# A change to a kernel

A Trainium2 kernel in Tile for eight cores. Each change is traced through the code before it is run; then its result is given, and at the end why.

## The inputs

From the reference program:

~~~python
D_MODEL = 2048
BATCH = 1
SEQ = 256
DEPTH = 1
CONV_CH = D_MODEL // 2
CONV_K = 31
HEAD_DIM = 128
HEADS_PER_GROUP = 4
DILATED_GROUPS = ((128, 1), (512, 4), (2048, 16))
N_GROUPS = len(DILATED_GROUPS)
N_ATTN_HEADS = HEADS_PER_GROUP * N_GROUPS
ATTN_WIDTH = N_ATTN_HEADS * HEAD_DIM
ATTN_OUT_WIDTH = HEADS_PER_GROUP * HEAD_DIM
BAND_BLOCK = 128
OFF_Q = 2 * CONV_CH
OFF_K = OFF_Q + ATTN_WIDTH
OFF_V = OFF_K + ATTN_WIDTH
OFF_G = OFF_V + ATTN_WIDTH
IN_COLS = OFF_G + 2 * D_MODEL
PEER_HEADS = 8
PEER_NKEYS = 128
PEER_EXPERTS = PEER_NKEYS * PEER_NKEYS
PEER_TOPK = 16
PEER_QDIM = 256
PEER_HALF = PEER_QDIM // 2
PEER_CHUNK = 128
EPS = 1e-6
kernel_name = "hybrid_conv_dilatedattn_peer_adaln"
_drawn_inputs = setup_float32
def setup_float32(seed: int = 0) -> dict:
    key = jax.random.key(0)
    ks = jax.random.split(key, 24)
    D, L = D_MODEL, DEPTH
    nrm = lambda k, shape, s: jax.random.normal(k, shape, jnp.float32) * s
    return {
        "x": nrm(ks[0], (BATCH, SEQ, D), 1.0),
        "c": nrm(ks[1], (BATCH, D), 1.0),
        "norm1_g": 1.0 + nrm(ks[2], (L, D), 0.02),
        "norm2_g": 1.0 + nrm(ks[3], (L, D), 0.02),
        "w_ada": nrm(ks[4], (L, D, 6 * D), 0.5 * D ** -0.5),
        "b_ada": nrm(ks[5], (L, 6 * D), 0.01),
        "w_in": nrm(ks[6], (L, D, IN_COLS), D ** -0.5),
        "conv_dw": nrm(ks[7], (L, CONV_K, CONV_CH), CONV_K ** -0.5),
        "conv_db": nrm(ks[8], (L, CONV_CH), 0.01),
        "conv_ln_g": 1.0 + nrm(ks[9], (L, CONV_CH), 0.02),
        "conv_ln_b": nrm(ks[10], (L, CONV_CH), 0.01),
        "w_conv_out": nrm(ks[11], (L, CONV_CH, D), CONV_CH ** -0.5),
        "b_conv_out": nrm(ks[12], (L, D), 0.01),
        "q_norm_g": 1.0 + nrm(ks[13], (L, N_ATTN_HEADS, HEAD_DIM), 0.02),
        "k_norm_g": 1.0 + nrm(ks[14], (L, N_ATTN_HEADS, HEAD_DIM), 0.02),
        "w_attn_o": nrm(ks[15], (L, ATTN_OUT_WIDTH, D), ATTN_OUT_WIDTH ** -0.5),
        "w_out": nrm(ks[16], (L, D, D), D ** -0.5),
        "peer_w_q": nrm(ks[17], (L, D, PEER_HEADS * PEER_QDIM), D ** -0.5),
        "peer_sub_keys": nrm(ks[18], (L, PEER_HEADS, 2, PEER_NKEYS, PEER_HALF), PEER_HALF ** -0.5),
        "peer_w_up": nrm(ks[19], (L, PEER_EXPERTS, D), D ** -0.5),
        "peer_w_down": nrm(ks[20], (L, PEER_EXPERTS, D), PEER_HEADS ** -0.5),
    }
def setup_float32(seed=0):
    import zlib
    import numpy as np
    out = dict(_drawn_inputs(seed))
    spreads = {}
    factors = {'norm1_g': 8.0,
     'norm2_g': 22.509,
     'b_ada': 6.273,
     'conv_db': 35.296,
     'conv_ln_g': 25.219,
     'conv_ln_b': 52.955,
     'b_conv_out': 37.258,
     'q_norm_g': 8.0,
     'k_norm_g': 8.0}
    for name, (base, spread) in spreads.items():
        noise = np.random.default_rng([zlib.crc32(name.encode()), seed]).standard_normal(out[name].shape)
        drawn = base * np.exp(spread * noise) if base else spread * noise
        out[name] = __import__('jax').numpy.asarray(drawn.astype(out[name].dtype))
    for name, factor in factors.items():
        out[name] = (out[name] * factor).astype(out[name].dtype)
    return out
def setup_inputs():
    return {k: jnp.asarray(v).astype(jnp.bfloat16) for k, v in setup_float32(0).items()}
~~~

## The kernel

This version passes the check below. Parts that the changes do not touch are left out, as marked.

~~~python
import contextlib
import concourse.bass as bass
from concourse import mybir
from concourse.masks import make_identity
G8 = [list(range(8))]
E8 = ("core_a", "core_b", "hbm")
F32 = mybir.dt.float32
F16 = mybir.dt.float16
BF = mybir.dt.bfloat16
I32 = mybir.dt.int32
U32 = mybir.dt.uint32
A = mybir.ActivationFunctionType
O = mybir.AluOpType
AX = mybir.AxisListType
EPS = 1e-6
DEPTH = 4
OFF_Q, OFF_K, OFF_V, OFF_G = 2048, 3584, 5120, 6656
def input_shard_spec():
    return {
        "norm2_g": (None, E8),
        "conv_dw": (None, None, E8),
        "conv_db": (None, E8),
# ... lines 23 to 32 left out
    }
def exchange(tc, items):
    with tc.collective(replica_groups=G8, shared_outs=[it[0] for it in items], sems=len(items)) as cc:
        incs = []
        for sem, (o, i, kind, pat) in zip(cc.sems, items):
            incs.append(cc.remote_dma_broadcast_einops(o, i, remote_sem=sem, **{kind: pat}))
        return [cc.wait_inc(sem, inc, acquire=[it[0]]) for sem, inc, it in zip(cc.sems, incs, items)]
def kernel(tc, ins, outs):
    nc = tc.nc
    ET = mybir.EngineType
    with tc.manual_schedule(engines={ET.PE, ET.DVE, ET.Activation, ET.SP}):
        _body(tc, ins, outs)
def _body(tc, ins, outs):
    nc = tc.nc
    V, S, P, T = nc.vector, nc.scalar, nc.gpsimd, nc.tensor
    flight, holds = [], []
    def behind(i, other, why):
        tc.add_manual_dep(i.ins, other.ins.name, mybir.DependencyInfo(mybir.DependencyClass.Sync, mybir.DependencyReason.DATA), reason=why)
    depth = [DEPTH]
    def load(out, in_):
        i = nc.sync.dma_start(out=out, in_=in_)
        if len(flight) >= depth[0]:
            behind(i, flight[-depth[0]], "load depth")
        while holds:
            behind(i, holds.pop(), "exchange first")
        flight.append(i)
    def rsqrt(o, x_, tmp, n):
        V.tensor_single_scalar(tmp[:, 0:n].bitcast(I32), x_.bitcast(I32), 1, op=O.arith_shift_right)
        V.tensor_scalar(o.bitcast(I32), tmp[:, 0:n].bitcast(I32), -1.0, 1597463007.0, op0=O.mult, op1=O.add)
        for _ in range(2):
            V.tensor_tensor(tmp[:, 0:n], o, o, op=O.mult)
            V.scalar_tensor_tensor(tmp[:, 0:n], tmp[:, 0:n], -0.5, x_, op0=O.mult, op1=O.mult)
            V.scalar_tensor_tensor(o, tmp[:, 0:n], 1.5, o, op0=O.add, op1=O.mult)
    out = outs[0]
    with contextlib.ExitStack() as es:
        cst = es.enter_context(tc.sbuf_pool(name="cst", bufs=1))
        big = es.enter_context(tc.sbuf_pool(name="big", bufs=1))
        upp = es.enter_context(tc.sbuf_pool(name="upp", bufs=1))
        act = es.enter_context(tc.sbuf_pool(name="act", bufs=1))
        sm = es.enter_context(tc.sbuf_pool(name="sm", bufs=1))
        ps = es.enter_context(tc.psum_pool(name="ps", bufs=1))
        K = 1024
        def pa(name, bufs=4):
            return ps.tile([128, 512], F32, name=name, tag="a", bufs=bufs)
        def ptr(name, dt=F16):
            return ps.tile([128, 1024], dt, name=name, tag="t", bufs=2)
        def pss(name, shape=(128, 512), dt=F32):
            return ps.tile(list(shape), dt, name=name, tag="s", bufs=2)
        cT = cst.tile([128, 16], BF, name="cT")
        nc.sync.dma_start(out=cT[:], in_=ins["c"][0].rearrange("(p j) -> p j", p=128))
        xv = ins["x"][0].rearrange("(a p) d -> p a d", p=128)
        x = act.tile([128, 2, 2048], BF, name="x", offset=0)
        for a_ in range(2):
            for h in range(2):
                nc.scalar.dma_start(out=x[:, a_, h * 1024:(h + 1) * 1024], in_=xv[:, a_, h * 1024:(h + 1) * 1024])
        vecB = cst.tile([34, 128], BF, name="vecB")
        nc.scalar.dma_start(out=vecB[0:31, :], in_=ins["conv_dw"][0])
        nc.scalar.dma_start(out=vecB[31:32, :], in_=ins["conv_db"][:, :])
        nc.scalar.dma_start(out=vecB[32:33, :], in_=ins["conv_ln_g"][:, :])
        nc.scalar.dma_start(out=vecB[33:34, :], in_=ins["conv_ln_b"][:, :])
        wada = ins["w_ada"][0].rearrange("(p j) n -> p j n", p=128)
        ada = [upp.tile([128, 16, 256], BF, name=f"ada{c}", offset=c * 8 * K) for c in range(5)]
        def load_ada(c):
            for h in range(4):
                load(ada[c][:, h * 4:h * 4 + 4], wada[:, h * 4:h * 4 + 4, bass.ds(pid * 256 + c * 2048, 256)])
        wao = big.tile([128, 4, 256], BF, name="wao", offset=60 * K)
        load(wao[:], ins["w_attn_o"][0].rearrange("(r p) n -> p r n", p=128))
        sdma = nc.sync.dma_start
        pid = nc.partition_id()
        vecA = cst.tile([16, 128], BF, name="vecA")
        sdma(out=vecA[:], in_=ins["norm1_g"][0].rearrange("(j p) -> j p", p=128))
        bad = cst.tile([6, 256], BF, name="bad")
        sdma(out=bad[:], in_=ins["b_ada"][0].rearrange("(ch f) -> ch f", ch=6)[:, bass.ds(pid * 256, 256)])
        load_ada(0)
        load_ada(1)
        unit = nc.snap(pid % 6) if hasattr(nc, "snap") else pid % 6
        par = pid % 2
        grp = unit // 2
        win = ins["w_in"][0].rearrange("(k p) n -> p k n", p=128)
        def load_w(dst, col, w=256, step=4):
            for h in range(0, 16, step):
                load(dst[:, h:h + step], win[:, h:h + step, bass.ds(col, w)])
        wg = big.tile([128, 2, 16, 128], BF, name="wg", offset=0)
        wqk = big.tile([128, 16, 512], BF, name="wqk", offset=8 * K)
        wv = big.tile([128, 16, 256], BF, name="wv", offset=24 * K)
        wgt = big.tile([128, 2, 16, 256], BF, name="wgt", offset=32 * K)
# ... lines 119 to 123 left out
        vecC = cst.tile([8, 128], BF, name="vecC")
        sdma(out=vecC[0:2, :], in_=ins["norm2_g"][0].rearrange("(j p) -> j p", p=128))
        sdma(out=vecC[2:4, :], in_=ins["b_conv_out"][0].rearrange("(j p) -> j p", p=128))
        sdma(out=vecC[4:6, :], in_=ins["q_norm_g"][0, bass.ds(unit * 2, 2), :])
        sdma(out=vecC[6:8, :], in_=ins["k_norm_g"][0, bass.ds(unit * 2, 2), :])
        skey = sm.tile([128, 2, 128], BF, name="skey")
        sdma(out=skey[:], in_=ins["peer_sub_keys"][0, 0].rearrange("a n e -> n a e"))
# ... lines 131 to 133 left out
        wco = big.tile([128, 8, 256], BF, name="wco", offset=56 * K)
        for h in range(2):
            load(wco[:, h * 4:h * 4 + 4], ins["w_conv_out"][0].rearrange("(r p) n -> p r n", p=128)[:, h * 4:h * 4 + 4])
        xo = sm.tile([128, 2, 256], BF, name="xo")
        sdma(out=xo[:], in_=xv[:, :, bass.ds(pid * 256, 256)])
# ... lines 139 to 141 left out
        id32 = cst.tile([128, 128], F32, name="id32")
        make_identity(nc, id32[:])
        iota = cst.tile([128, 128], F16, name="iota")
        P.iota(iota[:], pattern=[[1, 128]], base=0, channel_multiplier=0, allow_small_or_imprecise_dtypes=True)
        dist = act.tile([128, 512], I32, name="dist", offset=24 * K)
        P.iota(dist[:].rearrange("p (a b) -> p a b", a=2), pattern=[[128, 2], [-1, 256]], base=0, channel_multiplier=1)
        id16 = cst.tile([128, 128], F16, name="id16")
        V.tensor_copy(id16[:], id32[:])
        idb = cst.tile([128, 128], BF, name="idb")
        V.tensor_copy(idb[:], id32[:])
        ones = cst.tile([128, 128], F32, name="ones")
        V.memset(ones[:], 1.0)
        wrm = cst.tile([128, 512], BF, name="wrm")
        V.memset(wrm[:], 0.5)
        def warm(n, pool=pa):
            pw = pool("pw")
            for _ in range(n):
                T.matmul(pw[:], idb[:], wrm[:], start=True, stop=True)
        u = sm.tile([128, 286], F16, name="u")
        V.memset(u[:, 0:30], 0.0)
        th = sm.tile([128, 16], F32, name="th")
        S.activation(th[:], cT[:], A.Tanh, scale=0.5)
        sc_ = sm.tile([128, 16], F32, name="sc_")
        V.scalar_tensor_tensor(sc_[:], th[:], 1.0, cT[:], op0=O.add, op1=O.mult)
        sil = cst.tile([128, 16, 2], F16, name="sil")
        V.tensor_scalar(sil[:, :, 0], sc_[:], 0.5, None, op0=O.mult)
        V.scalar_tensor_tensor(sil[:, :, 1], sc_[:], 0.5, sil[:, :, 0], op0=O.mult, op1=O.subtract)
        xss = sm.tile([128, 2, 2], F32, name="xss")
        xn = act.tile([128, 2, 2048], F16, name="xn", offset=8 * K)
        xsc = act.tile([128, 2, 1024], F32, name="xsc", offset=16 * K)
        for a_ in range(2):
# ... lines 173 to 175 left out
        xr = sm.tile([128, 2], F32, name="xr")
        xs1 = sm.tile([128, 2], F32, name="xs1")
        rtmp = sm.tile([128, 8], F32, name="rtmp")
# ... lines 179 to 181 left out
        for a_ in range(2):
# ... lines 183 to 185 left out
        for ct in range(2):
            T.transpose(vpa[:, 64 + 6 * ct:70 + 6 * ct], bad[:, ct * 128:(ct + 1) * 128], idb[0:6, 0:6])
        vTA = cst.tile([128, 28], F32, name="vTA")
# ... lines 189 to 192 left out
        mod = cst.tile([128, 6, 2], F32, name="mod")
        def gemv(chs, name, between=None):
            n = len(chs)
            gp = pss(name)
# ... lines 197 to 213 left out
        vT = cst.tile([128, 42], F32, name="vT")
        V.tensor_copy(vT[:, 0:34], vps[:, 0:34])
        lnh = cst.tile([128, 2], F32, name="lnh")
        V.tensor_scalar(lnh[:], vT[:, 32:34], 0.5, None, op0=O.mult)
        dg = upp.tile([128, 31, 128], BF, name="dg", offset=48 * K)
        def taps(k0, k1):
            for k in range(k0, k1):
                V.tensor_scalar(dg[:, k, :], idb[:], vT[:, k:k + 1], 0.5, op0=O.mult, op1=O.mult)
        taps(0, 12)
        xT = []
        for q in range(4):
            pt = ps.tile([128, 4, 256], F16, name=f"xT{q}", tag="a", bufs=4)
# ... lines 226 to 230 left out
        m1r = sm.tile([128, 8, 4], F32, name="m1r")
        exchange(tc, [(m1r[:], mod[:, 0:2, :].rearrange("p a b -> p (a b)"), "repeat", "R p f -> S p R f")])
        a1 = sm.tile([128, 16], F32, name="a1")
# ... lines 234 to 236 left out
        hT = act.tile([128, 16, 256], F16, name="hT", offset=16 * K)
# ... lines 238 to 244 left out
        qss = sm.tile([128, 2, 4], F32, name="qss")
        qn = upp.tile([128, 2, 512], F16, name="qn", offset=56 * K)
        vv = sm.tile([128, 2, 256], F16, name="vv")
        sq_ = sm.tile([128, 2, 128], F32, name="sq_")
        qr = sm.tile([128, 2, 4], F32, name="qr")
        pqk = [pa("pqk0"), None]
        def qk(a_, n0, n1):
            for n in range(n0, n1):
                k = korder[n]
                T.matmul(pqk[a_][:], hT[:, k, a_ * 128:(a_ + 1) * 128], wqk[:, k, :], start=(n == 0), stop=(n == 15))
        def qksq(a_):
            for i in range(4):
                S.activation(sq_[:, i % 2, :], pqk[a_][:, i * 128:(i + 1) * 128], A.Square, accum_out=qss[:, a_, i:i + 1])
# ... lines 258 to 263 left out
        msk = act.tile([128, 3, 512], F32, name="msk", offset=26 * K)
        dtmp = act.tile([128, 512], I32, name="dtmp", offset=32 * K)
# ... lines 266 to 271 left out
        bias = upp.tile([128, 2, 256], F32, name="bias", offset=62 * K)
# ... lines 273 to 284 left out
        for i in range(2):
            for n, k in enumerate(korder):
                T.matmul(pg[:, i * 256:(i + 1) * 256], wg[:, i, k, :], hT[:, k, :], start=(n == 0), stop=(n == 15))
        pv = pa("pv")
        def vproj(a_):
            for k in range(16):
                T.matmul(pv[:, a_ * 256:(a_ + 1) * 256], hT[:, k, a_ * 128:(a_ + 1) * 128], wv[:, k, :], start=(k == 0), stop=(k == 15))
        tg = sm.tile([128, 256], F32, name="tg")
        S.activation(tg[:], pg[:, 256:512], A.Tanh, scale=0.5)
# ... lines 294 to 296 left out
        qkg = cst.tile([128, 2], F32, name="qkg")
        V.scalar_tensor_tensor(qkg[:], vT[:, 38:40], 128.0 ** -0.5, vT[:, 40:42], op0=O.mult, op1=O.mult)
        qkT = act.tile([128, 4, 256], F16, name="qkT", offset=32 * K)
        ptq = [ptr("ptq0"), ptr("ptq1")]
        for a_ in range(2):
            for i in range(4):
                T.transpose(ptq[i // 2][:, i % 2 * 256 + a_ * 128:i % 2 * 256 + (a_ + 1) * 128], qn[:, a_, i * 128:(i + 1) * 128], id16[:])
        vproj(0)
# ... lines 305 to 308 left out
        md = sm.tile([128, 8], F32, name="md")
        mdv = md[:].rearrange("p (a j t) -> p a j t", a=2, j=2)
        nm = sm.tile([128, 4], F32, name="nm")
        sb_ = act.tile([128, 4, 256], F32, name="sb_", offset=28 * K)
        pr = upp.tile([128, 4, 256], F16, name="pr", offset=58 * K)
        prT = upp.tile([128, 4, 256], F16, name="prT", offset=60 * K)
        def score(ix):
            a_, j = ix // 2, ix % 2
            p_ = pss(f"psc{ix}")
            T.matmul(p_[:, 0:256], qkT[:, j, a_ * 128:(a_ + 1) * 128], qkT[:, 2 + j, :], start=True, stop=True)
            V.tensor_tensor(sb_[:, ix, :], p_[:, 0:256], bias[:, a_, :], op=O.add)
            V.reduce_max(mdv[:, a_, j, 0:1], sb_[:, ix, :], axis=AX.X)
            V.tensor_scalar(nm[:, ix:ix + 1], mdv[:, a_, j, 0:1], -1.0, None, op0=O.mult)
            S.activation(pr[:, ix, :], sb_[:, ix, :], A.Exp, bias=nm[:, ix:ix + 1], accum_out=mdv[:, a_, j, 1:2])
        def probT(ix):
            a_ = ix // 2
            pt = ptr(f"ptp{ix}")
            for kk in range(a_ + 1):
                T.transpose(pt[:, kk * 128:(kk + 1) * 128], pr[:, ix, kk * 128:(kk + 1) * 128], id16[:])
            S.copy(prT[:, ix, 0:(a_ + 1) * 128], pt[:, 0:(a_ + 1) * 128])
        def attnv(ix):
            a_, j = ix // 2, ix % 2
            for kk in range(a_ + 1):
                T.matmul(po[:, ix * 128:(ix + 1) * 128], prT[:, ix, kk * 128:(kk + 1) * 128], vv[:, kk, j * 128:(j + 1) * 128],
                         start=(kk == 0), stop=(kk == a_))
        tgt = act.tile([128, 4, 256], F32, name="tgt", offset=24 * K)
        pgt = [pa("pgt0"), None]
        def gate(i, ct, k0=0, k1=16):
            for k in range(k0, k1):
                T.matmul(pgt[i][:, ct * 256:(ct + 1) * 256], wgt[:, i, k, ct * 128:(ct + 1) * 128], hT[:, k, :],
                         start=(k == 0), stop=(k == 15))
        pc = pa("pc")
        def conv(k0, k1):
            for k in range(k0, k1):
                T.matmul(pc[:, 0:256], dg[:, k, :], u[:, k:k + 256], start=(k == 0), stop=(k == 30))
        score(0)
        score(1)
        conv(0, 31)
        cv = big.tile([128, 2, 256], F32, name="cv", offset=0)
# ... lines 348 to 353 left out
        vproj(1)
        mdr = sm.tile([128, 8, 8], F32, name="mdr")
        exchange(tc, [(mdr[:], md[:], "repeat", "R p f -> S p R f")])
        pst = pss("pst", (1, 512))
        T.matmul(pst[:], ones[:, 0:1], cv[:].rearrange("p a b -> p (a b)"), start=True, stop=True)
        cst_s = big.tile([1, 512], F32, name="cst_s", offset=2 * K)
        V.tensor_copy(cst_s[:], pst[:])
        str_ = big.tile([8, 512], F32, name="str_", offset=4 * K)
        exchange(tc, [(str_[:], cst_s[:], "repeat", "R p f -> S (R p) f")])
        S.copy(vv[:].rearrange("p a b -> p (a b)"), pv[:])
        probT(2)
        probT(3)
        gate(0, 0)
        po = pa("po")
        for ix in range(4):
            attnv(ix)
        pls = pss("pls")
        for a_ in range(2):
            for t_ in range(2):
                T.matmul(pls[:, a_ * 2 + t_:a_ * 2 + t_ + 1], str_[:, t_ * 256 + a_ * 128:t_ * 256 + (a_ + 1) * 128], ones[0:8, 0:1],
                         start=True, stop=True)
        gate(0, 1)
        m6 = mdr[:, 0:6, :].rearrange("p (g b) (c t) -> p g b c t", b=2, t=2)
        M = sm.tile([128, 2, 4], F32, name="M")
        V.tensor_tensor(M[:], m6[:, 0, :, :, 0], m6[:, 1, :, :, 0], op=O.max)
        V.tensor_tensor(M[:], M[:], m6[:, 2, :, :, 0], op=O.max)
        ex = sm.tile([128, 3, 2, 4], F32, name="ex")
# ... lines 381 to 383 left out
        zs = sm.tile([128, 3, 2, 4], F32, name="zs")
        for g in range(3):
            V.tensor_tensor(zs[:, g], ex[:, g], m6[:, g, :, :, 1], op=O.mult)
        zz = sm.tile([128, 2, 4], F32, name="zz")
# ... lines 388 to 390 left out
        fo = sm.tile([128, 4], F32, name="fo")
        V.tensor_tensor(fo[:], ex[:].rearrange("p g b c -> p (g b) c")[:, bass.ds(unit, 1), :].rearrange("p a c -> p (a c)"),
                        zz[:, bass.ds(par, 1), :].rearrange("p a c -> p (a c)"), op=O.mult)
        st = sm.tile([128, 2, 2], F32, name="st")
        V.tensor_scalar(st[:].rearrange("p a b -> p (a b)"), pls[:, 0:4], 1.0 / 1024, None, op0=O.mult)
        m2 = sm.tile([128, 2], F32, name="m2")
# ... lines 397 to 399 left out
        lnr = sm.tile([128, 4], F32, name="lnr")
        rsqrt(lnr[:, 0:2], m2[:], rtmp, 2)
        V.tensor_tensor(lnr[:, 2:4], lnr[:, 0:2], st[:, :, 0], op=O.mult)
        of = sm.tile([128, 4, 128], F16, name="of")
# ... lines 404 to 412 left out
        oT = sm.tile([128, 512], F16, name="oT")
        S.copy(oT[:], pot[:, 0:512])
        orr = act.tile([128, 8, 512], F16, name="orr", offset=8 * K)
        exchange(tc, [(orr[:], oT[:], "repeat", "R p f -> S p R f")])
        S.activation(tgt[:, 0:2, :].rearrange("p a b -> p (a b)"), pgt[0][:], A.Tanh, scale=0.5)
        ln1 = big.tile([128, 256], F32, name="ln1", offset=6 * K)
# ... lines 419 to 421 left out
        ln2 = big.tile([128, 256], F32, name="ln2", offset=7 * K)
        S.activation(ln2[:], ln1[:], A.Tanh)
        uf = sm.tile([128, 256], F16, name="uf")
        V.scalar_tensor_tensor(uf[:], ln2[:], 1.0, ln1[:], op0=O.add, op1=O.mult)
        ur = act.tile([128, 8, 256], F16, name="ur", offset=0)
        arrived = exchange(tc, [(ur[:], uf[:], "repeat", "R p f -> S p R f")])
        pgt[1] = pa("pgt1")
        gate(1, 0)
        gate(1, 1)
        osum = sm.tile([128, 2, 512], F16, name="osum")
# ... lines 432 to 434 left out
        S.activation(tgt[:, 2:4, :].rearrange("p a b -> p (a b)"), pgt[1][:], A.Tanh, scale=0.5)
        wo = big.tile([128, 16, 256], BF, name="wo", offset=48 * K)
# ... lines 437 to 439 left out
        wq = sm.tile([128, 16, 256], BF, name="wq", tag="wq")
# ... lines 441 to 443 left out
        def load_up(q):
            off = (8, 16, 24, 32, 40, 0, 56, 48)[q] * K
            if q in PEQ:
                t = big.tile([128, 2, 2048], BF, name=f"upr{q}", offset=off)
                raw.append(t)
                for i in range(2):
                    for h in range(2):
                        e = q * 2 + i
                        load(t[:, i, h * 1024:(h + 1) * 1024], ins["peer_w_up"][0, e * 128:(e + 1) * 128, h * 1024:(h + 1) * 1024])
                return
            t = big.tile([128, 8, 512], BF, name=f"upr{q}", offset=off)
            raw.append(t)
            for b in range(4):
                load(t[b * 32:(b + 1) * 32], ins["peer_w_up"][0, q * 256:(q + 1) * 256, b * 512:(b + 1) * 512].rearrange("(g e) f -> e g f", g=8))
        upT = []
        PEQ = ()
        def up_turn():
            e = len(upT)
            if e // 2 in PEQ:
                t = upp.tile([128, 16, 128], BF, name=f"upT{e}", offset=e * 4 * K)
                for h in range(2):
                    pt = ptr(f"ptu{e}_{h}", BF)
                    for k in range(8):
                        T.transpose(pt[:, k * 128:(k + 1) * 128], raw[e // 2][:, e % 2, h * 8 + k:2048:16], idb[:])
                    S.copy(t[:, h * 8:h * 8 + 8, :].rearrange("p a b -> p (a b)"), pt[:])
                upT.append([t[:, k, :] for k in range(16)])
                return
            t = upp.tile([128, 8, 4, 32], I32, name=f"upT{e}", offset=e * 4 * K)
            src = raw[e // 2][:, (e % 2) * 4:(e % 2) * 4 + 4, :].rearrange("p g f -> p (g f)").bitcast(I32)
            V.transpose(t[:].rearrange("p c g e -> p g c e"), src.rearrange("p (g i c) -> p g c i", g=4, i=32))
            v = t[:].rearrange("p c g e -> p (c g e)").bitcast(BF).rearrange("p (c n s) -> p c s n", c=8, s=2)
            upT.append([v[:, k // 2, k % 2, :] for k in range(16)])
        mg = sm.tile([128, 2, 256], F16, name="mg")
        yc = act.tile([128, 512], F32, name="yc", offset=4 * K)
        ya = act.tile([128, 512], F32, name="ya", offset=6 * K)
        pya = pa("pya")
        for ct in range(2):
# ... lines 481 to 486 left out
        for ct in range(2):
# ... lines 488 to 493 left out
        mr = act.tile([128, 2, 8, 256], F16, name="mr", offset=16 * K)
        arrived = exchange(tc, [(mr[:, ct], mg[:, ct, :], "repeat", "R p f -> S p R f") for ct in range(2)])
# ... lines 496 to 499 left out
        modr = sm.tile([128, 2, 256], F32, name="modr")
        v2 = sm.tile([128, 2, 2], F32, name="v2")
        V.scalar_tensor_tensor(v2[:, 1], mod[:, 4, :], 1.0, vT[:, 34:36], op0=O.add, op1=O.mult)
        V.tensor_scalar(v2[:, 0], mod[:, 2, :], 0.5, None, op0=O.mult)
        vh = sm.tile([128, 2, 2, 2], F16, name="vh")
        V.tensor_copy(vh[:, 0], v2[:])
        V.tensor_tensor(vh[:, 1], v2[:], vh[:, 0], op=O.subtract)
        pmb = pss("pmb")
        for i in range(2):
            for ct in range(2):
                for l in range(2):
                    T.matmul(pmb[:, (i * 2 + ct) * 128:(i * 2 + ct + 1) * 128], vh[:, l, i, ct:ct + 1].to_broadcast([128, 128]), id16[:],
                             start=(l == 0), stop=(l == 1))
        S.copy(modr[:].rearrange("p a b -> p (a b)"), pmb[:])
        ptm = [pa("ptm0"), pa("ptm1")]
        x1 = sm.tile([128, 2, 256], F32, name="x1")
        xq = act.tile([128, 2, 256], F32, name="xq", offset=10 * K)
        xa = sm.tile([128, 2, 256], F16, name="xa")
        ss = sm.tile([128, 2], F32, name="ss")
        x1q = act.tile([128, 2, 256], F32, name="x1q", offset=6 * K)
        ga2 = act.tile([128, 256], F32, name="ga2", offset=28 * K)
        xoa = act.tile([128, 2, 256], F32, name="xoa", offset=29 * K)
        V.tensor_tensor(ga2[:], modr[:, 0, :], modr[:, 1, :], op=O.mult)
        V.tensor_tensor(xoa[:], xo[:], modr[:, 1, :].unsqueeze(1).to_broadcast([128, 2, 256]), op=O.mult)
        for a_ in range(2):
            for i, k in enumerate([0, 2, 4, 6, 8, 10, 12, 14, 1, 3, 5, 7, 9, 11, 13, 15]):
                T.matmul(ptm[a_][:, 0:256], mr[:, k % 2, k // 2, a_ * 128:(a_ + 1) * 128], wo[:, k, :], start=(i == 0), stop=(i == 15))
        psh = pss("psh")
        for ct in range(2):
            T.matmul(psh[0:1, ct * 128:(ct + 1) * 128], mod[:, 3, ct:ct + 1], id32[:], start=True, stop=True)
        shr = sm.tile([1, 256], F32, name="shr")
        S.copy(shr[:], psh[0:1, 0:256])
        ga2 = act.tile([128, 256], F32, name="ga2", offset=28 * K)
        xoa = act.tile([128, 2, 256], F32, name="xoa", offset=29 * K)
        V.tensor_tensor(ga2[:], modr[:, 0, :], modr[:, 1, :], op=O.mult)
        V.tensor_tensor(xoa[:], xo[:], modr[:, 1, :].unsqueeze(1).to_broadcast([128, 2, 256]), op=O.mult)
        xaT = act.tile([16, 2, 16, 128], F16, name="xaT", offset=8 * K)
        pxt = []
        def xa_half(a_):
            V.tensor_tensor(xq[:, a_, :], ptm[a_][:, 0:256], ga2[:], op=O.mult)
            V.tensor_tensor(xa[:, a_, :], xq[:, a_, :], xoa[:, a_, :], op=O.add)
            t = [ps.tile([128, 8, 128], F16, name=f"pxt{a_}{h}", tag="ta"[a_], bufs=(2, 4)[a_]) for h in range(2)]
            for k in range(16):
                T.transpose(t[k // 8][0:16, k % 8, :], xa[:, a_, k:256:16], id16[:])
            pxt.append(t)
        def x1_half(a_):
            V.tensor_tensor(x1[:, a_, :], ptm[a_][:, 0:256], modr[:, 0, :], op=O.mult)
            V.tensor_tensor(x1[:, a_, :], x1[:, a_, :], xo[:, a_, :], op=O.add)
            S.activation(x1q[:, a_, :], x1[:, a_, :], A.Square, accum_out=ss[:, a_:a_ + 1])
        def xaT_half(a_):
            V.tensor_copy(xaT[:, a_, 0:8, :], pxt[a_][0][0:16])
            S.copy(xaT[:, a_, 8:16, :], pxt[a_][1][0:16])
        xa_half(0)
        x1_half(0)
        xa_half(1)
        xaT_half(0)
        x1_half(1)
        xaT_half(1)
        for k in range(16):
            T.matmul(psh[0:16, 256 + k:257 + k], shr[:, k:256:16], ones[0:1, 0:1], start=True, stop=True)
        sh16 = sm.tile([16, 16], F16, name="sh16")
        S.copy(sh16[:], psh[0:16, 256:272])
        ssr = sm.tile([128, 8, 2], F32, name="ssr")
        sh2r = sm.tile([128, 16], F16, name="sh2r")
        xr2 = act.tile([128, 2, 16, 128], F16, name="xr2", offset=0)
        items = [(xr2[:, a_].rearrange("p k t -> p (k t)"), xaT[:, a_].rearrange("p k t -> p (k t)"), "repeat", "R p f -> S (R p) f")
                 for a_ in range(2)]
        items.insert(1, (ssr[:], ss[:], "repeat", "R p f -> S p R f"))
        arrived = exchange(tc, items + [(sh2r[:], sh16[:], "repeat", "R p f -> S (R p) f")])
        skT = cst.tile([128, 2, 128], BF, name="skT")
        skp = ptr("skp", BF)
        for a_ in range(2):
            T.transpose(skp[:, a_ * 128:(a_ + 1) * 128], skey[:, a_, :], idb[:])
        S.copy(skT[:].rearrange("p a b -> p (a b)"), skp[:, 0:256])
        warm(10)
        st2 = sm.tile([128, 2], F32, name="st2")
        V.reduce_sum(st2[:], ssr[:].rearrange("p r a -> p a r"), axis=AX.X)
        r2 = sm.tile([128, 2], F32, name="r2")
        V.tensor_scalar(st2[:], st2[:], 1.0 / 2048, EPS, op0=O.mult, op1=O.add)
        rsqrt(r2[:], st2[:], rtmp, 2)
        up_turn()
        pnb = pss("pnb")
        for a_ in range(2):
            T.matmul(pnb[:, a_ * 128:(a_ + 1) * 128], r2[:, a_:a_ + 1].to_broadcast([128, 128]), id32[:], start=True, stop=True)
        warm(6)
        rs = sm.tile([128, 256], F16, name="rs")
        V.tensor_copy(rs[:], pnb[:, 0:256])
        h2 = act.tile([128, 16, 258], F16, name="h2", offset=24 * K)
# ... lines 588 to 594 left out
        for _ in range(7):
            up_turn()
        x1h = sm.tile([128, 2, 256], F16, name="x1h")
        x1l = sm.tile([128, 2, 256], F16, name="x1l")
        qT = sm.tile([128, 2, 256], F16, name="qT")
        qb = sm.tile([128, 2], F32, name="qb")
# ... lines 601 to 609 left out
        sc = act.tile([128, 4, 128], F32, name="sc", offset=12 * K)
        psc = pa("pscore")
        for a_ in range(2):
# ... lines 613 to 616 left out
        ga = act.tile([128, 16, 256], F16, name="ga", offset=16 * K)
        ub = sm.tile([128, 16], F32, name="ub")
        def up(e):
            p_ = pa(f"pu{e}")
            for k in range(16):
                T.matmul(p_[:, 0:257], upT[e][k], h2[:, k, 0:257], start=(k == 0), stop=(k == 15))
            S.copy(ub[:, e:e + 1], p_[:, 256:257])
            S.activation(ga[:, e, :], p_[:, 0:256], A.Gelu, bias=ub[:, e:e + 1])
        ada.append(sm.tile([128, 16, 256], BF, name="ada5", tag="wq"))
        load_ada(5)
        sct = sm.tile([128, 2, 128], F32, name="sct")
        tv = sm.tile([128, 4, 16], F32, name="tv")
        ti = sm.tile([128, 4, 16], U32, name="ti")
# ... lines 630 to 642 left out
        up(2)
        up(3)
        tf = sm.tile([128, 4, 16], F16, name="tf")
        V.tensor_copy(tf[:], ti[:])
        lst = act.tile([16, 3, 256], F16, name="lst", offset=14 * K)
        cand = act.tile([128, 2, 16, 16], F32, name="cand", offset=8 * K)
        cdt = act.tile([128, 2, 256], F32, name="cdt", offset=10 * K)
        top = sm.tile([128, 2, 16], F32, name="top")
        ci = sm.tile([128, 2, 16], U32, name="ci")
        for a_ in range(2):
# ... lines 653 to 655 left out
        for a_ in range(2):
            V.max(top[:, a_, 0:8], cf[a_])
        for a_ in range(2):
            V.match_replace(out=cdt[:, a_], in_to_replace=top[:, a_, 0:8], in_values=cf[a_], imm_value=-3e38)
        for a_ in range(2):
            V.max(top[:, a_, 8:16], cdt[:, a_])
        ee = sm.tile([128, 2, 16], F32, name="ee")
        e2 = sm.tile([128, 2, 16], F32, name="e2")
        es_ = sm.tile([128, 2], F32, name="es_")
        V.tensor_tensor(ee[:], top[:], top[:, :, 0:1].to_broadcast([128, 2, 16]), op=O.subtract)
        S.activation(ee[:], ee[:], A.Tanh, scale=0.5)
        for a_ in range(2):
# ... lines 668 to 672 left out
        cij = sm.tile([128, 2, 2, 16], U32, name="cij")
        V.tensor_single_scalar(cij[:, 0], ci[:], 4, op=O.logical_shift_right)
        V.tensor_single_scalar(cij[:, 1], ci[:], 15, op=O.bitwise_and)
        cfl = sm.tile([128, 2, 32], F16, name="cfl")
        V.tensor_copy(cfl[:], cij[:].rearrange("p i a k -> p i (a k)"))
        oh = sm.tile([128, 2, 32, 16], F16, name="oh")
        ef = sm.tile([128, 2, 32], F32, name="ef")
# ... lines 680 to 682 left out
        pk = sm.tile([128, 3, 2, 16], F16, name="pk")
# ... lines 684 to 696 left out
        up(6)
# ... lines 698 to 702 left out
        lr = sm.tile([128, 3, 32], F16, name="lr")
        exchange(tc, [(lr[:], lst[:], "rearrange", "R k c (S t) -> S (R k) c t")])
        up_turn()
        up_turn()
        up(7)
        lrf = sm.tile([128, 3, 32], F32, name="lrf")
        V.tensor_copy(lrf[:], lr[:])
        oh1 = upp.tile([128, 32, 128], F16, name="oh1", offset=0)
        oh2 = upp.tile([128, 32, 128], F16, name="oh2", offset=8 * K)
        gs = upp.tile([128, 2, 8, 16, 16], F16, name="gs", offset=16 * K)
        gr = upp.tile([128, 2, 8, 16, 16], F16, name="gr", offset=24 * K)
        osq = sm.tile([128, 2, 4, 128], F16, name="osq")
        def onehots(q):
            for t in range(q * 4, q * 4 + 4):
                V.tensor_scalar(oh1[:, t, :], iota[:], lrf[:, 0, t:t + 1], lrf[:, 2, t:t + 1], op0=O.is_equal, op1=O.mult)
                if q in (0, 1, 2, 7):
                    S.activation(osq[:, q % 2, t % 4, :], iota[:], A.Square, scale=-1.0, bias=lrf[:, 1, t:t + 1])
                else:
                    (P if q in (3, 4, 5, 6) else V).tensor_scalar(oh2[:, t, :], iota[:], lrf[:, 1, t:t + 1], None, op0=O.is_equal)
            if q in (0, 1, 2, 7):
                S.activation(oh2[:, q * 4:q * 4 + 4, :].rearrange("p a b -> p (a b)"), osq[:, q % 2].rearrange("p a b -> p (a b)"),
                             A.Relu, scale=-1.0, bias=ones[:, 0:1])
        qorder = (0, 1, 3, 2, 4, 7, 5, 6)
        def outer(n):
            q = qorder[n]
            p_ = pss(f"pG{q}")
            for i in range(4):
                T.matmul(p_[:, i * 128:(i + 1) * 128], oh2[:, q * 4 + i, :], oh1[:, q * 4 + i, :], start=True, stop=True)
            dst = gs[:, q // 4, :, :, q % 4 * 4:q % 4 * 4 + 4].rearrange("p s n t -> p t (s n)")
            S.copy(dst, p_[:].rearrange("p (t n) -> p t n", t=4))
        def half(u):
            exchange(tc, [(gr[:, u].rearrange("p s n t -> p s (n t)"), gs[:, u].rearrange("p s n t -> p s (n t)"), "rearrange", "R P S F -> S P R F")])
        def weigh(u, e0, e1):
            v = ga[:, e0:e1, :].rearrange("p e (r u t) -> p u e r t", r=8, u=2)[:, u]
            V.tensor_tensor(v, v, gr[:, u, :, e0:e1, :].rearrange("p r e t -> p e r t"), op=O.mult)
# ... lines 738 to 767 left out
        for q in range(8):
            t = big.tile([128, 2, 2048], BF, name=f"wd{q}", offset=(8, 16, 24, 32, 40, 0, 56, 48)[q] * K)
# ... lines 770 to 775 left out
        def cols(c, ap):
            j0, n = chunks[c]
            return ap.rearrange("p (r j) -> p r j", j=32)[:, :, j0:j0 + n // 8]
        sp, rp, fr = [], [], []
        for c, (t0, n) in enumerate(chunks):
            o_ = (0, 4, 6)[c]
            sp.append(upp.tile([128, 2, 8, n], F16, name=f"sp{c}", offset=(32 + o_) * K))
            rp.append(upp.tile([128, 2, 8, n], F16, name=f"rp{c}", offset=(40 + o_) * K))
            fr.append(upp.tile([n, 8, 256], BF, name=f"fr{c}", offset=(48 + 4 * c) * K))
        def scatter(c, cts):
            exchange(tc, [(rp[c][:, ct], sp[c][:, ct], "rearrange", "R P S F -> S P R F") for ct in cts])
        idp = sm.tile([128, 128], F16, name="idp")
# ... lines 788 to 791 left out
        def begin(c):
            t0, n = chunks[c]
            pf[c] = pss(f"pf{c}")
            for l, v in enumerate((x1h, x1l)):
                for a_ in range(2):
                    T.matmul(pf[c][a_ * n // 2:(a_ + 1) * n // 2, 0:256], idp[:, (0, 64, 96)[c]:(0, 64, 96)[c] + n // 2], v[:, a_, :], start=(l == 0), stop=False, skip_group_check=True)
        def finish(c):
            t0, n = chunks[c]
            for ct in range(2):
                for r in range(8):
                    T.matmul(pf[c][0:n, ct * 128:(ct + 1) * 128], rp[c][:, ct, r, :], idg[:, ct, :], start=False, stop=(r == 7), skip_group_check=True)
            fs = sm.tile([n, 256], BF, name=f"fs{c}")
            V.tensor_copy(fs[:], pf[c][0:n, 0:256])
            exchange(tc, [(fr[c][:], fs[:], "repeat", "R p f -> S p R f")])
            nc.sync.dma_start(out=out[0].rearrange("(r j) d -> r j d", j=32)[:, t0:t0 + n // 8, :], in_=fr[c][:].rearrange("p r f -> p (r f)"))
        def evac(k, o_, i_):
            if k % 2:
                V.tensor_copy(o_, i_)
            else:
                S.copy(o_, i_)
        pd = [pa(f"pd0_{s}") for s in range(4)]
        for e in range(16):
# ... lines 814 to 823 left out
            if e == 7:
# ... lines 825 to 827 left out
                idg = sm.tile([128, 2, 128], F16, name="idg")
# ... lines 829 to 859 left out
~~~

## The check

Each version is built for the chip and then run in the instruction-level simulator with its race detector on. The run must end, and the outputs must be finite and agree with the reference within bounds. A version can fail by a data race, a semaphore race, a deadlock, NaN or inf, wrong values, a read of memory that it has not written, or a refusal by the build. The simulator fills memory that was never written with NaN and refuses most reads of bytes that still belong to an earlier tile. Tile gives a tile its slot at its first write; tiles of one tag take their slots in the order in which the code first writes them, while other ready work may be reordered; a deadlock over slots is found when the kernel is built.

## Change 1, to the kernel above

~~~diff
--- before.py
+++ after.py
@@ -78,33 +78,30 @@
             return ps.tile([128, 1024], dt, name=name, tag="t", bufs=2)
         def pss(name, shape=(128, 512), dt=F32):
             return ps.tile(list(shape), dt, name=name, tag="s", bufs=2)
-        cT = cst.tile([128, 16], BF, name="cT")
-        nc.sync.dma_start(out=cT[:], in_=ins["c"][0].rearrange("(p j) -> p j", p=128))
         xv = ins["x"][0].rearrange("(a p) d -> p a d", p=128)
         x = act.tile([128, 2, 2048], BF, name="x", offset=0)
-        for a_ in range(2):
-            for h in range(2):
-                nc.scalar.dma_start(out=x[:, a_, h * 1024:(h + 1) * 1024], in_=xv[:, a_, h * 1024:(h + 1) * 1024])
-        vecB = cst.tile([34, 128], BF, name="vecB")
-        nc.scalar.dma_start(out=vecB[0:31, :], in_=ins["conv_dw"][0])
-        nc.scalar.dma_start(out=vecB[31:32, :], in_=ins["conv_db"][:, :])
-        nc.scalar.dma_start(out=vecB[32:33, :], in_=ins["conv_ln_g"][:, :])
-        nc.scalar.dma_start(out=vecB[33:34, :], in_=ins["conv_ln_b"][:, :])
+        cT = cst.tile([128, 16], BF, name="cT")
+        nc.scalar.dma_start(out=cT[:], in_=ins["c"][0].rearrange("(p j) -> p j", p=128))
+        for a_ in range(2):
+            nc.scalar.dma_start(out=x[:, a_, :], in_=xv[:, a_, :])
         wada = ins["w_ada"][0].rearrange("(p j) n -> p j n", p=128)
         ada = [upp.tile([128, 16, 256], BF, name=f"ada{c}", offset=c * 8 * K) for c in range(5)]
         def load_ada(c):
             for h in range(4):
                 load(ada[c][:, h * 4:h * 4 + 4], wada[:, h * 4:h * 4 + 4, bass.ds(pid * 256 + c * 2048, 256)])
-        wao = big.tile([128, 4, 256], BF, name="wao", offset=60 * K)
-        load(wao[:], ins["w_attn_o"][0].rearrange("(r p) n -> p r n", p=128))
         sdma = nc.sync.dma_start
         pid = nc.partition_id()
+        load_ada(0)
         vecA = cst.tile([16, 128], BF, name="vecA")
         sdma(out=vecA[:], in_=ins["norm1_g"][0].rearrange("(j p) -> j p", p=128))
         bad = cst.tile([6, 256], BF, name="bad")
         sdma(out=bad[:], in_=ins["b_ada"][0].rearrange("(ch f) -> ch f", ch=6)[:, bass.ds(pid * 256, 256)])
-        load_ada(0)
         load_ada(1)
+        vecB = cst.tile([34, 128], BF, name="vecB")
+        sdma(out=vecB[0:31, :], in_=ins["conv_dw"][0])
+        sdma(out=vecB[31:32, :], in_=ins["conv_db"][:, :])
+        sdma(out=vecB[32:33, :], in_=ins["conv_ln_g"][:, :])
+        sdma(out=vecB[33:34, :], in_=ins["conv_ln_b"][:, :])
         unit = nc.snap(pid % 6) if hasattr(nc, "snap") else pid % 6
         par = pid % 2
         grp = unit // 2
@@ -131,6 +128,8 @@
         load_w(wv, unit * 256 + OFF_V)
         load_w(wgt[:, 0], pid * 256 + OFF_G)
         load_w(wgt[:, 1], pid * 256 + OFF_G + 2048)
+        wao = big.tile([128, 4, 256], BF, name="wao", offset=60 * K)
+        load(wao[:], ins["w_attn_o"][0].rearrange("(r p) n -> p r n", p=128))
         wco = big.tile([128, 8, 256], BF, name="wco", offset=56 * K)
         for h in range(2):
             load(wco[:, h * 4:h * 4 + 4], ins["w_conv_out"][0].rearrange("(r p) n -> p r n", p=128)[:, h * 4:h * 4 + 4])
@@ -286,8 +285,8 @@
             for n, k in enumerate(korder):
                 T.matmul(pg[:, i * 256:(i + 1) * 256], wg[:, i, k, :], hT[:, k, :], start=(n == 0), stop=(n == 15))
         pv = pa("pv")
-        def vproj(a_):
-            for k in range(16):
+        def vproj(a_, k0=0, k1=16):
+            for k in range(k0, k1):
                 T.matmul(pv[:, a_ * 256:(a_ + 1) * 256], hT[:, k, a_ * 128:(a_ + 1) * 128], wv[:, k, :], start=(k == 0), stop=(k == 15))
         tg = sm.tile([128, 256], F32, name="tg")
         S.activation(tg[:], pg[:, 256:512], A.Tanh, scale=0.5)
@@ -301,7 +300,7 @@
         for a_ in range(2):
             for i in range(4):
                 T.transpose(ptq[i // 2][:, i % 2 * 256 + a_ * 128:i % 2 * 256 + (a_ + 1) * 128], qn[:, a_, i * 128:(i + 1) * 128], id16[:])
-        vproj(0)
+        vproj(0, 0, 8)
         V.scalar_tensor_tensor(u[:, 30:286], tg[:], 1.0, pg[:, 0:256], op0=O.add, op1=O.mult)
         for i in range(2):
             V.tensor_scalar(qkT[:, i, :], ptq[0][:, i * 256:(i + 1) * 256], qkg[:, i:i + 1], None, op0=O.mult)
@@ -341,9 +340,10 @@
         def conv(k0, k1):
             for k in range(k0, k1):
                 T.matmul(pc[:, 0:256], dg[:, k, :], u[:, k:k + 256], start=(k == 0), stop=(k == 30))
+        conv(0, 6)
         score(0)
         score(1)
-        conv(0, 31)
+        conv(6, 31)
         cv = big.tile([128, 2, 256], F32, name="cv", offset=0)
         S.activation(cv[:, 0, :], pc[:, 0:256], A.Identity, bias=vT[:, 31:32])
         S.activation(cv[:, 1, :], pc[:, 0:256], A.Square, bias=vT[:, 31:32])
@@ -351,7 +351,7 @@
         score(3)
         probT(0)
         probT(1)
-        vproj(1)
+        vproj(0, 8, 16)
         mdr = sm.tile([128, 8, 8], F32, name="mdr")
         exchange(tc, [(mdr[:], md[:], "repeat", "R p f -> S p R f")])
         pst = pss("pst", (1, 512))
@@ -360,19 +360,19 @@
         V.tensor_copy(cst_s[:], pst[:])
         str_ = big.tile([8, 512], F32, name="str_", offset=4 * K)
         exchange(tc, [(str_[:], cst_s[:], "repeat", "R p f -> S (R p) f")])
-        S.copy(vv[:].rearrange("p a b -> p (a b)"), pv[:])
         probT(2)
         probT(3)
+        vproj(1)
+        S.copy(vv[:].rearrange("p a b -> p (a b)"), pv[:])
+        pls = pss("pls")
+        for a_ in range(2):
+            for t_ in range(2):
+                T.matmul(pls[:, a_ * 2 + t_:a_ * 2 + t_ + 1], str_[:, t_ * 256 + a_ * 128:t_ * 256 + (a_ + 1) * 128], ones[0:8, 0:1],
+                         start=True, stop=True)
         gate(0, 0)
         po = pa("po")
         for ix in range(4):
             attnv(ix)
-        pls = pss("pls")
-        for a_ in range(2):
-            for t_ in range(2):
-                T.matmul(pls[:, a_ * 2 + t_:a_ * 2 + t_ + 1], str_[:, t_ * 256 + a_ * 128:t_ * 256 + (a_ + 1) * 128], ones[0:8, 0:1],
-                         start=True, stop=True)
-        gate(0, 1)
         m6 = mdr[:, 0:6, :].rearrange("p (g b) (c t) -> p g b c t", b=2, t=2)
         M = sm.tile([128, 2, 4], F32, name="M")
         V.tensor_tensor(M[:], m6[:, 0, :, :, 0], m6[:, 1, :, :, 0], op=O.max)
@@ -413,8 +413,6 @@
         oT = sm.tile([128, 512], F16, name="oT")
         S.copy(oT[:], pot[:, 0:512])
         orr = act.tile([128, 8, 512], F16, name="orr", offset=8 * K)
-        exchange(tc, [(orr[:], oT[:], "repeat", "R p f -> S p R f")])
-        S.activation(tgt[:, 0:2, :].rearrange("p a b -> p (a b)"), pgt[0][:], A.Tanh, scale=0.5)
         ln1 = big.tile([128, 256], F32, name="ln1", offset=6 * K)
         V.tensor_tensor(ln1[:], cv[:, 0, :], plb[:, 0:256], op=O.mult)
         V.tensor_tensor(ln1[:], ln1[:], plb[:, 256:512], op=O.subtract)
@@ -424,7 +422,8 @@
         uf = sm.tile([128, 256], F16, name="uf")
         V.scalar_tensor_tensor(uf[:], ln2[:], 1.0, ln1[:], op0=O.add, op1=O.mult)
         ur = act.tile([128, 8, 256], F16, name="ur", offset=0)
-        arrived = exchange(tc, [(ur[:], uf[:], "repeat", "R p f -> S p R f")])
+        gate(0, 1)
+        arrived = exchange(tc, [(o_[:], i_[:], "repeat", "R p f -> S p R f") for o_, i_ in ((orr, oT), (ur, uf))])
         pgt[1] = pa("pgt1")
         gate(1, 0)
         gate(1, 1)
@@ -432,6 +431,7 @@
         o3 = orr[:, 0:6, :].rearrange("p (g b) f -> p g b f", b=2)
         V.tensor_tensor(osum[:], o3[:, 0], o3[:, 1], op=O.add)
         V.tensor_tensor(osum[:], osum[:], o3[:, 2], op=O.add)
+        S.activation(tgt[:, 0:2, :].rearrange("p a b -> p (a b)"), pgt[0][:], A.Tanh, scale=0.5)
         S.activation(tgt[:, 2:4, :].rearrange("p a b -> p (a b)"), pgt[1][:], A.Tanh, scale=0.5)
         wo = big.tile([128, 16, 256], BF, name="wo", offset=48 * K)
         for h in range(4):
@@ -504,6 +504,12 @@
         vh = sm.tile([128, 2, 2, 2], F16, name="vh")
         V.tensor_copy(vh[:, 0], v2[:])
         V.tensor_tensor(vh[:, 1], v2[:], vh[:, 0], op=O.subtract)
+        warm(2)
+        psh = pss("psh")
+        for ct in range(2):
+            T.matmul(psh[0:1, ct * 128:(ct + 1) * 128], mod[:, 3, ct:ct + 1], id32[:], start=True, stop=True)
+        shr = sm.tile([1, 256], F32, name="shr")
+        S.copy(shr[:], psh[0:1, 0:256])
         pmb = pss("pmb")
         for i in range(2):
             for ct in range(2):
@@ -511,6 +517,11 @@
                     T.matmul(pmb[:, (i * 2 + ct) * 128:(i * 2 + ct + 1) * 128], vh[:, l, i, ct:ct + 1].to_broadcast([128, 128]), id16[:],
                              start=(l == 0), stop=(l == 1))
         S.copy(modr[:].rearrange("p a b -> p (a b)"), pmb[:])
+        for k in range(16):
+            T.matmul(psh[0:16, 256 + k:257 + k], shr[:, k:256:16], ones[0:1, 0:1], start=True, stop=True)
+        sh16 = sm.tile([16, 16], F16, name="sh16")
+        S.copy(sh16[:], psh[0:16, 256:272])
+        warm(4)
         ptm = [pa("ptm0"), pa("ptm1")]
         x1 = sm.tile([128, 2, 256], F32, name="x1")
         xq = act.tile([128, 2, 256], F32, name="xq", offset=10 * K)
@@ -524,15 +535,6 @@
         for a_ in range(2):
             for i, k in enumerate([0, 2, 4, 6, 8, 10, 12, 14, 1, 3, 5, 7, 9, 11, 13, 15]):
                 T.matmul(ptm[a_][:, 0:256], mr[:, k % 2, k // 2, a_ * 128:(a_ + 1) * 128], wo[:, k, :], start=(i == 0), stop=(i == 15))
-        psh = pss("psh")
-        for ct in range(2):
-            T.matmul(psh[0:1, ct * 128:(ct + 1) * 128], mod[:, 3, ct:ct + 1], id32[:], start=True, stop=True)
-        shr = sm.tile([1, 256], F32, name="shr")
-        S.copy(shr[:], psh[0:1, 0:256])
-        ga2 = act.tile([128, 256], F32, name="ga2", offset=28 * K)
-        xoa = act.tile([128, 2, 256], F32, name="xoa", offset=29 * K)
-        V.tensor_tensor(ga2[:], modr[:, 0, :], modr[:, 1, :], op=O.mult)
-        V.tensor_tensor(xoa[:], xo[:], modr[:, 1, :].unsqueeze(1).to_broadcast([128, 2, 256]), op=O.mult)
         xaT = act.tile([16, 2, 16, 128], F16, name="xaT", offset=8 * K)
         pxt = []
         def xa_half(a_):
@@ -542,42 +544,38 @@
             for k in range(16):
                 T.transpose(t[k // 8][0:16, k % 8, :], xa[:, a_, k:256:16], id16[:])
             pxt.append(t)
-        def x1_half(a_):
+        def x1_half(a_, first=lambda: None):
             V.tensor_tensor(x1[:, a_, :], ptm[a_][:, 0:256], modr[:, 0, :], op=O.mult)
             V.tensor_tensor(x1[:, a_, :], x1[:, a_, :], xo[:, a_, :], op=O.add)
+            first()
             S.activation(x1q[:, a_, :], x1[:, a_, :], A.Square, accum_out=ss[:, a_:a_ + 1])
-        def xaT_half(a_):
-            V.tensor_copy(xaT[:, a_, 0:8, :], pxt[a_][0][0:16])
+        def xaT_act(a_):
             S.copy(xaT[:, a_, 8:16, :], pxt[a_][1][0:16])
         xa_half(0)
         x1_half(0)
         xa_half(1)
-        xaT_half(0)
-        x1_half(1)
-        xaT_half(1)
-        for k in range(16):
-            T.matmul(psh[0:16, 256 + k:257 + k], shr[:, k:256:16], ones[0:1, 0:1], start=True, stop=True)
-        sh16 = sm.tile([16, 16], F16, name="sh16")
-        S.copy(sh16[:], psh[0:16, 256:272])
+        x1_half(1, lambda: xaT_act(0))
+        for a_ in range(2):
+            V.tensor_copy(xaT[:, a_, 0:8, :], pxt[a_][0][0:16])
+        xaT_act(1)
         ssr = sm.tile([128, 8, 2], F32, name="ssr")
         sh2r = sm.tile([128, 16], F16, name="sh2r")
         xr2 = act.tile([128, 2, 16, 128], F16, name="xr2", offset=0)
         items = [(xr2[:, a_].rearrange("p k t -> p (k t)"), xaT[:, a_].rearrange("p k t -> p (k t)"), "repeat", "R p f -> S (R p) f")
                  for a_ in range(2)]
-        items.insert(1, (ssr[:], ss[:], "repeat", "R p f -> S p R f"))
-        arrived = exchange(tc, items + [(sh2r[:], sh16[:], "repeat", "R p f -> S (R p) f")])
+        arrived = exchange(tc, [(sh2r[:], sh16[:], "repeat", "R p f -> S (R p) f"), (ssr[:], ss[:], "repeat", "R p f -> S p R f")] + items)
         skT = cst.tile([128, 2, 128], BF, name="skT")
         skp = ptr("skp", BF)
         for a_ in range(2):
             T.transpose(skp[:, a_ * 128:(a_ + 1) * 128], skey[:, a_, :], idb[:])
         S.copy(skT[:].rearrange("p a b -> p (a b)"), skp[:, 0:256])
         warm(10)
+        up_turn()
         st2 = sm.tile([128, 2], F32, name="st2")
         V.reduce_sum(st2[:], ssr[:].rearrange("p r a -> p a r"), axis=AX.X)
         r2 = sm.tile([128, 2], F32, name="r2")
         V.tensor_scalar(st2[:], st2[:], 1.0 / 2048, EPS, op0=O.mult, op1=O.add)
         rsqrt(r2[:], st2[:], rtmp, 2)
-        up_turn()
         pnb = pss("pnb")
         for a_ in range(2):
             T.matmul(pnb[:, a_ * 128:(a_ + 1) * 128], r2[:, a_:a_ + 1].to_broadcast([128, 128]), id32[:], start=True, stop=True)
@@ -592,7 +590,7 @@
         holds.append(arrived[-1])
         for q in range(2, 8):
             load_up(q)
-        for _ in range(7):
+        for _ in range(4):
             up_turn()
         x1h = sm.tile([128, 2, 256], F16, name="x1h")
         x1l = sm.tile([128, 2, 256], F16, name="x1l")
@@ -642,6 +640,7 @@
         up(1)
         up(2)
         up(3)
+        up_turn()
         tf = sm.tile([128, 4, 16], F16, name="tf")
         V.tensor_copy(tf[:], ti[:])
         lst = act.tile([16, 3, 256], F16, name="lst", offset=14 * K)
@@ -694,7 +693,6 @@
         for i in range(2):
             V.reduce_sum(ef[:, i], oh[:, i], axis=AX.X)
         V.tensor_copy(pk[:, 0:2].rearrange("p i a k -> p i (a k)"), ef[:])
-        up(6)
         pl = ptr("pl")
         for i in range(3):
             for a_ in range(2):
@@ -703,8 +701,11 @@
         lr = sm.tile([128, 3, 32], F16, name="lr")
         exchange(tc, [(lr[:], lst[:], "rearrange", "R k c (S t) -> S (R k) c t")])
         up_turn()
+        up(6)
         up_turn()
         up(7)
+        up_turn()
+        up_turn()
         lrf = sm.tile([128, 3, 32], F32, name="lrf")
         V.tensor_copy(lrf[:], lr[:])
         oh1 = upp.tile([128, 32, 128], F16, name="oh1", offset=0)
~~~

### Trace

1. Hunks in order.
 - Prologue: `cT` moves from the SP queue to the Activation queue; `x` becomes two DMAs; `vecB` moves to SP behind `load_ada(1)`; `load_ada(0)` moves ahead of `vecA` and `bad`; the `wao` load moves behind `wgt`.
 - `vproj` gains `k0, k1`; `vproj(0)` is split 0..8 and 8..16, and `vproj(1)` moves behind `probT(3)` with the `vv` copy.
 - `conv` is split 0..6 and 6..31 around `score(0)` and `score(1)`.
 - `pls` (tag "s") moves ahead of `gate(0, 0)`; `gate(0, 1)` moves behind `uf`.
 - The `orr` and `ur` exchanges merge into one collective with two semaphores; the `tgt[:, 0:2]` Tanh moves behind `osum`.
 - `psh`, `shr` and `sh16` move up around `pmb`; `warm(2)` and `warm(4)` are added on tag "a"; the second `ga2` and `xoa` go.
 - The `xaT` copies are reordered; the last exchange becomes sh2r, ssr, xr2[0], xr2[1].
 - `up_turn` calls are redistributed and `up(6)` moves behind the `lr` exchange.

2. Prologue names. `load_ada` uses `pid` inside its body, and `pid = nc.partition_id()` stands before the first call. `wao` needs `load` and `ins` only. Can SP stall for ever? A load waits for `flight[-4]`, an earlier load on the same queue, and nothing printed puts anything in `holds` here. `vecB` gets its 31 + 1 + 1 + 1 = 34 rows, all before the printed read of `vps` into `vT`. The two `x` DMAs cover columns 0..2047 for both `a_`, the same bytes as four halves.

3. `wao` occupies big 60K..62K (4*256*2 = 2 KiB) and `wco` 56K..60K (8*256*2 = 4 KiB). They stay disjoint. `wgt` is 32K..48K. The late load meets no tile, and its first use cannot precede the attention output.

4. Split `vproj`. The group in `pv[:, 0:256]` opens with `start=(k == 0)` in the first call and ends at k=15 in the second. Does another `start` in that bank clear its bits in between? The Trainium skill's PSUM page says that one first matmul clears the bits of the whole bank it lands in, on the 32-partition quadrants that it writes. The PE work printed between uses `pc`, `psc*` and `ptp*`, each in its own bank. `vproj(1)`, whose k=0 clears the bank, comes after the second half ended; it leaves data alone, so columns 0..255 stand. `S.copy(vv...)` follows `vproj(1)` and `attnv` follows the copy: every byte of `vv` is written before use.

5. Split `conv`. k=0..5 reads `dg[:, 0..5]`, made by `taps(0, 12)`, and `u[:, k:k+256]`, at most column 260. `u[:, 30:286]` is written by the `scalar_tensor_tensor` right after `vproj(0, 0, 8)`, and columns 0..29 by the memset. Then k=6..30 continues with `start=False` until `stop` at 30. The scores between lie in tag "s". `pc`'s first write remains after `pv`'s and before `pgt0`'s.

6. Tag "a", four slots. The printed first writes run pqk0, pqk1, pg, pv, pc, pgt0, po, then possibly a hidden `plb`, then pgt1. Question: does keeping `pgt0` until after `gate(1, 1)` starve `pgt1`? At that time `pgt0` is held; `po` and `plb` may be; `pc` was freed by the two `cv` activations and `pv` by the `vv` copy, both earlier on ACT. A slot remains. Both Tanh reads precede `pya` in the code and wait on PE gates already issued, so `pya` also finds a slot.

7. `gate(0, 1)` starts a new group in the bank of finished `gate(0, 0)`. Nothing reads `pgt[0]` before the later Tanh, so no reader meets that write. `hT` at act 16K..24K must survive to `gate(1, 1)`: `tgt` begins at 24K, `orr` ends at 16K, and `ur` ends at 4K.

8. `pls` on tag "s" follows `pst` as before. PE now waits for `str_` before `gate(0, 0)` and `attnv`. Is that a cycle across cores? Each core's send of `cst_s` needs `pst`, issued on PE well before `pls`, and the DVE copy. No core's send of `cst_s` depends on `gate` or `attnv`.

9. Merged exchange. The sources `oT` (ACT copy) and `uf` (DVE) are complete tiles; the outputs `orr` 8K..16K and `ur` 0..4K are both in `shared_outs`. Each item has its own semaphore through `zip(cc.sems, items)`, so no wait can be met by the other's increment. `uf` needs `ln1` from `plb` and `cv`, not `orr`, so the combined send has no loop. `osum` comes after the waits. `arrived` now has two entries; any use in lines 437 to 443 is left out.

10. `psh` earlier. Is `mod[:, 3]` written by then? Every line between the new place and the old one is printed and none writes `mod`; its writer already preceded. Tag "s": psh and pmb take the two slots together, and `psh` is written again after `pmb` while both are live, which two slots hold. The `shr` copy reads `psh[0:1, 0:256]` before the 16 matmuls, whose columns 256..271 are disjoint; PE waits for `shr`, ACT does not wait on those matmuls for it. `sh16` frees `psh` before `pnb`.

11. `warm(2)` and `warm(4)` write one "a" tile each, then ptm0 and ptm1 fill the other two slots. `pxt10` and `pxt11` (tag "a") reuse the pw slots, which have no reader and free when their matmuls end. `idb` and `wrm` exist long before.

12. Removed duplicates: the first `ga2` and `xoa` at 28K..29K and 29K..31K remain, written by DVE after the `modr` copy, and `xa_half` reads those names.

13. `xaT` is 2*16*128*2 = 8 KiB at act 8K..16K and overlaps `xq` at 10K..12K. Does the new ACT copy write it before the last `xq` read? `xaT_act(0)` runs inside `x1_half(1, ...)`, after `xa_half(1)` whose add is the last `xq` read, and the first write of `xaT` waits until `xq` has had its last use. `pxt[0]` is appended in `xa_half(0)`, `pxt[1]` in `xa_half(1)`. All four quarters get written: DVE does 0:8 for both `a_`, ACT 8:16 for both. The two engines read different `pxt` tiles, so different banks. `x1q` (6K..8K) lies under `xr2` (0..8K); its last write, Square(1), is before the exchange that lists `xr2` in `shared_outs`.

14. Exchange order: each item keeps its shape and own semaphore. `arrived[-1]` is now the wait for `xr2[:, 1]`, a genuine wait instruction, so the hold still refers to an arrival whose senders do not need the held loads.

15. Turns. Before, in the printed calls: 1 + 7 + 2 = 10. After, in the printed calls: 1 + 4 + 1 + 1 + 1 + 2 = 10. `up(1)` to `up(3)` run with five made; the turn behind `up(3)` makes `upT[5]`. By the printed calls alone, `up(6)` has at least seven made and `up(7)` at least eight. `up(4)` and `up(5)` are left out, but in index order they fall behind `up(3)`, with six made. `raw[2]` to `raw[4]` come from `load_up(2..7)`, ahead of the four turns. `upT[8]`, `upT[9]` at upp 32K..40K lie clear of `oh1`, `oh2`, `gs`, `gr` (0..32K).

16. Does the first `up_turn` ahead of `st2` block DVE on a load needing `st2`? `raw[0]` is loaded before the printed hold on the last exchange, whose sends precede it. No cycle shows.

17. Weighing: no fault is met in the printed lines. The riskiest new access is ACT's first write of `xaT` over `xq`, closed because that first write waits until `xq` has had its last use. Unseen lines (`gemv`, uses of `arrived`, `up(4)` and `up(5)`) leave some doubt. The forecast is a pass.

Verdict before the run: it passes the check (chance of passing: 86 in 100).

### Result

The version passed the check.

## Why change 1 passed

A near version read memory that it had not written, or went out of bounds:

~~~text
concourse.bass_interp.WorkerFailure: Worker process crashed during simulation: 1 (exit code 1), 2 (exit code 1), 3 (exit code 1), 4 (exit code 1), 5 (exit code 1), 6 (exit code 1), 7 (exit code 1), 8 (exit code 1)
Worker 1 raised RuntimeError: Attempt to read data for sbuf tensor modr_1039 (id: 95) accessed memory that's uninitialized
(The other workers' errors are in this exception's `raised`, and on stderr.)
~~~

From that version to this one:

~~~diff
--- before.py
+++ after.py
@@ -511,8 +511,4 @@
         shr = sm.tile([1, 256], F32, name="shr")
         S.copy(shr[:], psh[0:1, 0:256])
-        ga2 = act.tile([128, 256], F32, name="ga2", offset=28 * K)
-        xoa = act.tile([128, 2, 256], F32, name="xoa", offset=29 * K)
-        V.tensor_tensor(ga2[:], modr[:, 0, :], modr[:, 1, :], op=O.mult)
-        V.tensor_tensor(xoa[:], xo[:], modr[:, 1, :].unsqueeze(1).to_broadcast([128, 2, 256]), op=O.mult)
         pmb = pss("pmb")
         for i in range(2):
~~~

The easiest place to break was the block moved up around `pmb`. `modr` has one printed writer, `S.copy(modr[:].rearrange("p a b -> p (a b)"), pmb[:])`, and it is read by the products `ga2` and `xoa`. The kernel before the change computed that pair twice, both times after this copy. The change carries `psh` and `shr` above `pmb` and drops the second pair. The kept pair, `V.tensor_tensor(ga2[:], modr[:, 0, :], modr[:, 1, :], op=O.mult)` and its `xoa` line, still follows the copy, so its reads have a writer.

The near version differs by the pair standing between the `shr` copy and `pmb = pss("pmb")`. There nothing has written `modr`, and the run stops with `sbuf tensor modr_1039 ... uninitialized`. Keeping the later pair did not help, because the early reads come first in program order. The rule comes from the message and the check: a `V.tensor_tensor` may not read memory never written. Code order supplies no producer for a read placed above the only write.

`psh`, `shr` and `sh16` could move because none of them reads `modr` or `pmb`; they read `mod[:, 3]`, `id32`, `ones` and each other. The pass says nothing about the chip itself.

The trace in hindsight. The forecast was right. Step 12 decided it: the surviving `ga2` and `xoa` are "written by DVE after the `modr` copy". Step 17 ranked the `xaT` write over `xq` as riskier, while the near run broke on `modr`.

Step 14 is false in "a genuine wait instruction": `cc.wait_inc` by default only declares a count, executes nothing and holds no engine; later accesses of the acquired buffer wait. The index there is right, since `xr2[:, 1]` is the last item.

The turn counts of the printed calls recount to 10 and 10, and the step 13 ranges hold. Step 15 on `up(4)` and `up(5)`, and step 16 on where `raw[0]` is loaded, rested on left-out lines. The pass settles these for this check.

To carry over. When a block is moved above a copy and a duplicate is deleted, check for every value read there that its only writer still stands above each remaining read, and that the copy kept stands below that writer.
